# A change to a kernel

A Trainium2 kernel in Tile. Each change is traced through the code before it is run; then its result is given, and at the end why.

## The inputs

From the reference program:

~~~python
D_MODEL = 1024
BATCH = 1
SEQ = 512
DEPTH = 1
HG_HEADS = 8
HG_DK = 128
HG_DV = 128
HG_WIDTH = HG_HEADS * HG_DK
HG_VWIDTH = HG_HEADS * HG_DV
HG_CHUNK = 64
NSA_HEADS = 16
NSA_KV = 4
NSA_GROUP = NSA_HEADS // NSA_KV
NSA_DH = 64
NSA_WIDTH = NSA_HEADS * NSA_DH
NSA_KVW = NSA_KV * NSA_DH
CMP_LEN = 32
CMP_STRIDE = 16
CMP_HIDDEN = 256
SEL_BLOCK = 64
SEL_TOPK = 16
WINDOW = 512
Q_BLOCK = 64
ROPE_THETA = 500000.0
ROPE_DIM = NSA_DH // 4
D_FF = 4 * D_MODEL
PLE_DIM = 256
EPS = 1e-6
NEG = -1e30
IN_SIZES = [HG_WIDTH, HG_WIDTH, HG_VWIDTH, HG_VWIDTH,
            NSA_WIDTH, 6 * NSA_KVW, 3 * NSA_HEADS,
            D_MODEL, D_MODEL]
N_IN = int(sum(IN_SIZES))
SPLIT_POINTS = [int(v) for v in np.cumsum(IN_SIZES)[:-1]]
kernel_name = "hybrid_hgrn2_nsa_sandwich_block"
_drawn_inputs = setup_inputs
def setup_inputs(seed: int = 0) -> dict:
    key = jax.random.key(seed)
    k = jax.random.split(key, 24)
    f32 = jnp.float32
    nrm = lambda kk, shape, sc: jax.random.normal(kk, shape, f32) * sc
    gain = lambda kk, n: 1.0 + 0.05 * jax.random.normal(kk, (DEPTH, n), f32)
    return {
        "x": nrm(k[0], (BATCH, SEQ, D_MODEL), 1.0),
        "p": nrm(k[1], (DEPTH, BATCH, SEQ, PLE_DIM), 1.0),
        "w_in": nrm(k[2], (DEPTH, D_MODEL, N_IN), D_MODEL ** -0.5),
        "w_branch_a": nrm(k[3], (DEPTH, HG_VWIDTH, D_MODEL), HG_VWIDTH ** -0.5),
        "w_branch_b": nrm(k[4], (DEPTH, NSA_WIDTH, D_MODEL), NSA_WIDTH ** -0.5),
        "w_out": nrm(k[5], (DEPTH, D_MODEL, D_MODEL), D_MODEL ** -0.5),
        "norm_pre_mix": gain(k[6], D_MODEL),
        "norm_post_mix": gain(k[7], D_MODEL),
        "norm_pre_mlp": gain(k[8], D_MODEL),
        "norm_post_mlp": gain(k[9], D_MODEL),
        "hg_lb_logits": nrm(k[10], (DEPTH + 1, HG_WIDTH), 0.5),
        "hg_gnorm": gain(k[11], HG_DV),
        "cmp_pe_k": nrm(k[12], (DEPTH, CMP_LEN, NSA_DH), 0.1),
        "cmp_pe_v": nrm(k[13], (DEPTH, CMP_LEN, NSA_DH), 0.1),
        "cmp_wk1": nrm(k[14], (DEPTH, CMP_LEN * NSA_DH, CMP_HIDDEN), (CMP_LEN * NSA_DH) ** -0.5),
        "cmp_wk2": nrm(k[15], (DEPTH, CMP_HIDDEN, NSA_DH), CMP_HIDDEN ** -0.5),
        "cmp_wv1": nrm(k[16], (DEPTH, CMP_LEN * NSA_DH, CMP_HIDDEN), (CMP_LEN * NSA_DH) ** -0.5),
        "cmp_wv2": nrm(k[17], (DEPTH, CMP_HIDDEN, NSA_DH), CMP_HIDDEN ** -0.5),
        "w_up": nrm(k[18], (DEPTH, D_MODEL, D_FF), D_MODEL ** -0.5),
        "w_down": nrm(k[19], (DEPTH, D_FF, D_MODEL), D_FF ** -0.5),
        "w_ple": nrm(k[20], (DEPTH, PLE_DIM, D_MODEL), PLE_DIM ** -0.5),
        "w_ple_gate": nrm(k[21], (DEPTH, D_MODEL, D_MODEL), D_MODEL ** -0.5),
        "norm_ple": gain(k[22], D_MODEL),
    }
def setup_inputs(seed=0):
    import zlib
    import numpy as np
    out = dict(_drawn_inputs(seed))
    spreads = {}
    factors = {'cmp_pe_k': 8.0}
    for name, (base, spread) in spreads.items():
        noise = np.random.default_rng([zlib.crc32(name.encode()), seed]).standard_normal(out[name].shape)
        drawn = base * np.exp(spread * noise) if base else spread * noise
        out[name] = jnp.asarray(drawn.astype(out[name].dtype))
    for name, factor in factors.items():
        out[name] = (out[name] * factor).astype(out[name].dtype)
    return out
~~~

## The kernel

This version passes the check below.

~~~python
from contextlib import ExitStack
import concourse.bass as bass
import concourse.tile as tile
from concourse import mybir
from concourse._compat import with_exitstack
import concourse._compat as _compat
def _warn_once_fixed(msg, *args, **kwargs):
    pass
_compat.warn_once_per_call_stack = _warn_once_fixed
_compat.log.warn_once_per_call_stack = _warn_once_fixed
try:
    import concourse.bass as _b
    _b.log.warn_once_per_call_stack = _warn_once_fixed
except Exception:
    pass
FT = mybir.dt.float32
FR = mybir.dt.float32r
BF = mybir.dt.bfloat16
U8 = mybir.dt.uint8
AF = mybir.ActivationFunctionType
OP = mybir.AluOpType
AX = mybir.AxisListType
PSUM = bass.MemoryType.PSUM
DRAM = bass.MemoryType.DRAM
T = 512
D = 1024
NT = 4
NK = 8
EPS = 1e-6
HG = 8
LEVELS = [1, 2, 4, 8, 16, 32, 64]
C_KC, C_VC, C_KS, C_VS, C_KW, C_VW = (5120 + 256 * i for i in range(6))
C_NQ, C_GATE, C_GA, C_GB = 4096, 6656, 6704, 7728
@with_exitstack
def hybrid_layer(ctx: ExitStack, tc: tile.TileContext, x, p, w_in, w_branch_a, w_branch_b, w_out,
                 norm_pre_mix, norm_post_mix, norm_pre_mlp, norm_post_mlp, hg_lb_logits, hg_gnorm,
                 cmp_pe_k, cmp_pe_v, cmp_wk1, cmp_wk2, cmp_wv1, cmp_wv2, w_up, w_down, w_ple,
                 w_ple_gate, norm_ple, c_ident, c_rope, c_masks, c_causal, c_cmask, out):
    nc = tc.nc
    pe, act, dve, pool, sp = nc.tensor, nc.scalar, nc.vector, nc.gpsimd, nc.sync
    x, p, out = x[0], p[0, 0], out[0]
    w_in, w_branch_a, w_branch_b, w_out = w_in[0], w_branch_a[0], w_branch_b[0], w_out[0]
    w_up, w_down, w_ple, w_ple_gate = w_up[0], w_down[0], w_ple[0], w_ple_gate[0]
    cmp_pe, cmp_w1, cmp_w2 = ((cmp_pe_k[0], cmp_pe_v[0]), (cmp_wk1[0], cmp_wv1[0]),
                              (cmp_wk2[0], cmp_wv2[0]))
    const = ctx.enter_context(tc.tile_pool(name="const", bufs=1))
    wpool = [tc.alloc_tile_pool(name="wts", bufs=3, side="right")]
    scr = ctx.enter_context(tc.tile_pool(name="scr", bufs=1, space=DRAM))
    def row_bcast(ap, n):
        return bass.AP(tensor=ap.tensor, offset=ap.offset, ap=[[0, 128], [1, n]])
    def k_rows(w, r0, nk, c0, n):
        return w[r0:r0 + nk * 128, c0:c0 + n].rearrange("(k p) c -> p k c", p=128)
    ident = const.tile([128, 128], FT, name="ident")
    identr = const.tile([128, 128], FR, name="identr")
    identb = const.tile([128, 128], BF, name="identb")
    half = const.tile([128, 4], FT, name="half")
    dve.memset(half, -0.5)
    def split(hi, lo, src, lo_eng=None):
        act.copy(hi, src)
        (lo_eng or dve).tensor_sub(lo, src, hi)
    rec, marks = [], []
    def mark(m, w=1.0):
        marks.append((m.ins, w + (marks[-1][1] if marks else 0.0)))
    def spread(scale=1.0):
        n = len(rec)
        for i, ins in enumerate(rec):
            pos = i / n * scale * marks[-1][1] if marks else 0
            after = next((a for a, w in marks if w >= pos), None)
            if after is not None and i:
                tc.add_manual_dep(ins, after.name, mybir.DependencyInfo(
                    mybir.DependencyClass.NoSync, mybir.DependencyReason.DATA), reason="spread")
        rec.clear()
        marks.clear()
    def mm3(ps, lh, ll, rh, rl, first, last):
        rec.append(pe.matmul(ps, lh, rh, start=first, stop=False).ins)
        pe.matmul(ps, lh, rl, start=False, stop=False)
        pe.matmul(ps, ll, rh, start=False, stop=last)
    lo_eng = [dve]
    wcount = [0]
    def weights(parts, shape):
        a, b = shape
        wts = wpool[wcount[0] % len(wpool)]
        wcount[0] += 1
        raw = wts.tile([128, 1024], FT, name="raw", tag="raw", bufs=2 if wts is wpool[0] else 1)[:, :a * b].rearrange(
            "p (a b) -> p a b", a=a)
        for src, (p0, p1), (a0, a1), (c0, c1) in parts:
            sp.dma_start(raw[p0:p1, a0:a1, c0:c1], src)
        hi = wts.tile([128, 1024], FR, name="whi", tag="whi")[:, :a * b].rearrange(
            "p (a b) -> p a b", a=a)
        lo = wts.tile([128, 1024], FR, name="wlo", tag="wlo")[:, :a * b].rearrange(
            "p (a b) -> p a b", a=a)
        split(hi, lo, raw, lo_eng[0])
        return hi, lo
    def w_simple(w, r0, nk, c0, n):
        return weights([(k_rows(w, r0, nk, c0, n), (0, 128), (0, nk), (0, n))], (nk, n))
    def job_t(w, c0, mov, psp, m=128):
        hi, lo = w_simple(w, 0, NK, c0, m)
        ps = psp.tile([128, 512], FT, name="ps", tag="main")
        for k in range(NK):
            mm3(ps[:m], hi[:, k], lo[:, k], mov[0][:, k], mov[1][:, k], k == 0, k == NK - 1)
        return ps
    def job_n(chunks, stat, psp, evac):
        for t in range(NT):
            ps = psp.tile([128, 512], FT, name="ps", tag="main")
            for k in range(NK):
                hi, lo = chunks[k // 4]
                s = slice(t * 128, t * 128 + 128)
                pe_first, pe_last = k == 0, k == NK - 1
                o = ps[:, :256]
                rec.append(pe.matmul(o, stat[0][:, k, s], hi[:, k % 4], start=pe_first, stop=False).ins)
                pe.matmul(o, stat[0][:, k, s], lo[:, k % 4], start=False, stop=False)
                pe.matmul(o, stat[1][:, k, s], hi[:, k % 4], start=False, stop=pe_last)
            evac(t, ps[:, :256])
    def n_chunks(w, cols):
        res = []
        for r in range(2):
            parts, c = [], 0
            for c0, n in cols:
                parts.append((k_rows(w, r * 512, 4, c0, n), (0, 128), (0, 4), (c, c + n)))
                c += n
            res.append(weights(parts, (4, c)))
        return res
    def rstd(dst, ss, eps, pool_):
        m = pool_.tile(list(ss.shape), FT, name="ms", tag="ms")
        dve.tensor_scalar(m, ss, 1.0 / D, eps, op0=OP.mult, op1=OP.add)
        pool.tensor_tensor(dst, m, half[:, :ss.shape[1]], op=OP.pow)
    def transpose4(psp, srcs, tag="tr"):
        ps = psp.tile([128, 512], FT, name="tr", tag=tag)
        for i, s in enumerate(srcs):
            pe.transpose(ps[:, i * 128:(i + 1) * 128], s, ident)
        return ps
    ut_pool = tc.alloc_tile_pool(name="ut", reuse_waits="tile", bufs=1)
    uh = ut_pool.tile([128, NK, 512], FR, name="uh")
    ul = ut_pool.tile([128, NK, 512], FR, name="ul")
    mainp = tc.alloc_tile_pool(name="mainp", reuse_waits="tile", bufs=2, space=PSUM)
    with tc.tile_pool(name="pre", reuse_waits="tile", bufs=2) as pre, \
            tc.tile_pool(name="prep", reuse_waits="tile", bufs=2, space=PSUM) as prep:
        xs = [pre.tile([128, D], FT, name="xt", bufs=4) for _ in range(NT)]
        wn = pre.tile([8, 128], FT, name="wn", bufs=1)
        wcol = pre.tile([128, 8], FT, name="wcol", bufs=1)
        sp.dma_start(xs[0], x[0:128])
        sp.dma_start(ident, c_ident)
        sp.dma_start(wn, norm_pre_mix[0].rearrange("(k c) -> k c", c=128))
        first_chunks = n_chunks(w_in, [(C_KS, 128), (C_VS, 128)])
        for t in range(1, NT):
            sp.dma_start(xs[t], x[t * 128:(t + 1) * 128])
        act.copy(identr, ident)
        dve.tensor_copy(identb, ident)
        pw_ = prep.tile([128, 512], FT, name="tr", tag="tr")
        pe.transpose(pw_[:, :8], wn, ident[:8, :8])
        dve.tensor_copy(wcol, pw_[:, :8])
        for t in range(NT):
            sq = pre.tile([128, D], FT, name="sq")
            ss = pre.tile([128, 1], FT, name="ss")
            rs = pre.tile([128, 1], FT, name="rs")
            act.activation(sq, xs[t], AF.Square, accum_out=ss)
            rstd(rs, ss, EPS, pre)
            un = pre.tile([128, D], FT, name="un")
            dve.tensor_scalar(un, xs[t], rs, None, op0=OP.mult)
            for g in range(2):
                ps = transpose4(prep, [un[:, (4 * g + i) * 128:(4 * g + i + 1) * 128] for i in range(4)])
                for i in range(4):
                    k = 4 * g + i
                    src, s = ps[:, i * 128:i * 128 + 128], slice(t * 128, t * 128 + 128)
                    act.activation(uh[:, k, s], src, AF.Copy, scale=wcol[:, k:k + 1])
                    dve.scalar_tensor_tensor(ul[:, k, s], src, wcol[:, k:k + 1], uh[:, k, s].bitcast(FT),
                                             op0=OP.mult, op1=OP.subtract)
    gA_d = scr.tile([8, 128, 512], FT, name="gA_d")
    gB_d = scr.tile([8, 128, 512], FT, name="gB_d")
    yh_d = scr.tile([128, 8, 512], FT, name="yh_d")
    yl_d = scr.tile([128, 8, 512], FT, name="yl_d")
    def gate_tanh(c0, dst, pl, m0, m1):
        for m in range(m0, m1):
            pb = job_t(w_in, c0 + m * 128, (uh, ul), mainp)
            tg = pl.tile([128, 512], FT, name="gt", tag="gt")
            act.activation(tg, pb, AF.Tanh, scale=0.5)
            act.dma_start(dst[m], tg)
    ns_keep = tc.alloc_tile_pool(name="nsk", reuse_waits="tile", bufs=1, side="right")
    bd = ns_keep.tile([128, 4, 64], FT, name="bd")
    pool.memset(bd, 0.0)
    vch = ns_keep.tile([128, 4, 128], FR, name="vch")
    gate = ns_keep.tile([128, NT, 48], FT, name="gate")
    cmask = ns_keep.tile([128, NT, 32], FT, name="cmask")
    sp.dma_start(cmask, c_cmask.rearrange("(t p) n -> p t n", p=128))
    valid = ns_keep.tile([128, NT], FT, name="valid")
    dve.memset(valid, 1.0)
    dve.tensor_scalar(valid[:, 0:1], cmask[:, 0, 0:1], 0.0, None, op0=OP.is_equal)
    rope = ns_keep.tile([128, NT, 32], FT, name="rope")
    sp.dma_start(rope, c_rope.rearrange("(t p) n -> p t n", p=128))
    causal = ns_keep.tile([128, 128], BF, name="causal")
    cf = ns_keep.tile([128, 128], FT, name="cf")
    sp.dma_start(cf, c_causal)
    dve.tensor_copy(causal, cf)
    cp = tc.alloc_tile_pool(name="cp", reuse_waits="tile", bufs=1)
    prp = tc.alloc_tile_pool(name="prp", reuse_waits="tile", bufs=2, space=PSUM)
    def main_ps():
        return mainp.tile([128, 512], FT, name="ps", tag="main")
    def cmp_ps():
        return prp.tile([128, 512], FT, name="cps", tag="cp")
    pets = []
    for b in range(2):
        pet = cp.tile([128, 16], FT, name=f"pet{b}")
        pen = cp.tile([16, 128], FT, name="pen")
        sp.dma_start(pen, cmp_pe[b].rearrange("(j two) d -> j (two d)", two=2))
        pp = cmp_ps()
        pe.transpose(pp[:, :16], pen, ident[:16, :16])
        act.copy(pet, pp[:, :16])
        pets.append(pet)
    def cmp_load(b):
        kcd = [cp.tile([128, 512], FT, name=f"kcd{g}", bufs=2) for g in range(4)]
        for gp in range(2):
            ps = job_t(w_in, (C_KC, C_VC)[b] + gp * 128, (uh, ul), mainp)
            for j in range(2):
                src = ps[j * 64:j * 64 + 64]
                act.copy(kcd[2 * gp + j][0:64], src)
                dve.tensor_copy(kcd[2 * gp + j][64:128, 0:511], src[:, 1:512])
        return kcd
    def cmp_core(b, kcd):
        pet = pets[b]
        ph = cmp_ps()
        for a in range(2):
            xh = cp.tile([128, 8, 4, 32], FR, name="xh", bufs=2)
            xl = cp.tile([128, 8, 4, 32], FR, name="xl", bufs=2)
            for g in range(4):
                xf = cp.tile([128, 8, 32], FT, name="xf", bufs=2)
                pool.memset(xf[:, :, 31:32], 0.0)
                kv = kcd[g].rearrange("p (n j two) -> p j n two", j=8, two=2)
                dve.tensor_add(xf[:, :, 0:31], kv[:, :, a:a + 31, 0],
                               pet[:, 8 * a:8 * a + 8, None].to_broadcast([128, 8, 31]))
                split(xh[:, :, g], xl[:, :, g], xf)
            for c in range(2):
                hi, lo = w_simple(cmp_w1[b], (2 * a + c) * 512, 4, 0, 256)
                for k in range(4):
                    J = 4 * c + k
                    mm3(ph[:, :256], xh[:, J].rearrange("p g n -> p (g n)"),
                        xl[:, J].rearrange("p g n -> p (g n)"), hi[:, k], lo[:, k],
                        a == 0 and J == 0, a == 1 and J == 7)
        return ph
    def cmp_out(b, ph):
        hx = cp.tile([128, 256], FT, name="hx")
        act.copy(hx, ph[:, :256])
        ht = cp.tile([128, 256], FT, name="ht")
        act.activation(ht, hx, AF.Square)
        dve.tensor_scalar(ht, ht, 0.044715, 1.0, op0=OP.mult, op1=OP.add)
        dve.tensor_mul(ht, ht, hx)
        act.activation(ht, ht, AF.Tanh, scale=0.7978845608028654)
        dve.scalar_tensor_tensor(ht, ht, 1.0, hx, op0=OP.add, op1=OP.mult)
        pt = cmp_ps()
        for i in range(2):
            pe.transpose(pt[:, i * 128:i * 128 + 128], ht[:, i * 128:i * 128 + 128], ident)
        hT = cp.tile([128, 2, 128], FT, name="hT")
        act.copy(hT, pt[:, :256].rearrange("p (a b) -> p a b", a=2))
        w2 = cp.tile([128, 2, 128], FT, name="w2")
        for i in range(2):
            sp.dma_start(w2[:, :, i * 64:i * 64 + 64],
                         cmp_w2[b].rearrange("(k p) c -> p k c", p=128))
        po = cmp_ps()
        if b == 0:
            for i in range(2):
                pe.matmul(po[:, :128], w2[:, i], hT[:, i], start=(i == 0), stop=(i == 1))
            pov = po[:, :128].rearrange("p (g n) -> p g n", g=4)
            for j in range(2):
                act.activation(bd[j * 64:j * 64 + 64, :, j * 32:j * 32 + 32],
                               pov[j * 64:j * 64 + 64], AF.Copy, scale=0.5)
        else:
            for g in range(4):
                for i in range(2):
                    pe.matmul(po[:32, g * 64:g * 64 + 64], hT[:, i, g * 32:g * 32 + 32],
                              w2[:, i, 0:64], start=(i == 0), stop=(i == 1))
            vc = cp.tile([32, 4, 64], FT, name="vc")
            act.activation(vc, po[:32, :256].rearrange("p (g d) -> p g d", g=4), AF.Copy, scale=0.5)
            for r in range(0, 128, 32):
                act.copy(vch[r:r + 32, :, 0:64], vc)
                dve.tensor_sub(vch[r:r + 32, :, 64:128], vc, vch[0:32, :, 0:64])
    def gate_job():
        pg = job_t(w_in, C_GATE, (uh, ul), mainp, m=48)
        gt = cp.tile([48, 512], FT, name="gt")
        act.activation(gt, pg[:48], AF.Tanh, scale=0.5)
        pp = cmp_ps()
        for t in range(NT):
            pe.transpose(pp[:, t * 48:t * 48 + 48], gt[:, t * 128:t * 128 + 128], ident[:48, :48])
        dve.tensor_scalar(gate, pp[:, :192].rearrange("p (t n) -> p t n", t=4), 1.0, None, op0=OP.add)
        dve.tensor_mul(gate[:, :, 0:16], gate[:, :, 0:16],
                       valid[:, :, None].to_broadcast([128, 4, 16]))
    ns = tc.alloc_tile_pool(name="ns", reuse_waits="tile", bufs=2, side="right")
    def rope_apply(xn, t, H):
        c = rope[:, t, None, 0:16].to_broadcast([128, H, 16])
        s1 = rope[:, t, None, 16:24].to_broadcast([128, H, 8])
        s2 = rope[:, t, None, 24:32].to_broadcast([128, H, 8])
        a = ns.tile([128, H, 16], FT, name="ra", tag=f"ra{H}")
        b = ns.tile([128, H, 16], FT, name="rb", tag=f"rb{H}")
        pool.tensor_mul(a, xn[:, :, 0:16], c)
        pool.tensor_mul(b[:, :, 0:8], xn[:, :, 8:16], s1)
        pool.tensor_mul(b[:, :, 8:16], xn[:, :, 0:8], s2)
        pool.tensor_add(a, a, b)
        return a
    trp = [prp, "tr"]
    def tr_r(srcs):
        ps = trp[0].tile([128, 512], FR, name="trr", tag=trp[1])
        for i, s in enumerate(srcs):
            pe.transpose(ps[:, i * 128:(i + 1) * 128], s, identr)
        return ps
    def kv_job(pr, ck, cv, kdst, vdst, chunks=None):
        KH, KL, V = [], [], vdst
        st = ns.tile([128, 2, NT, 2, 128], FR, name="stage", bufs=1)
        hn, ln = st[:, 0], st[:, 1]
        def evac(t, ps):
            kn = ns.tile([128, 2, 64], FT, name="knat")
            act.copy(kn, ps[:, 0:128].rearrange("p (g d) -> p g d", g=2))
            ra = rope_apply(kn, t, 2)
            dve.tensor_copy(kn[:, :, 0:16], ra)
            k2 = kn[:, :, None, :].to_broadcast([128, 2, 2, 64])
            h2 = hn[:, t].rearrange("p g (a d) -> p g a d", a=2)
            act.copy(h2, k2)
            dve.tensor_sub(ln[:, t].rearrange("p g (a d) -> p g a d", a=2), k2, h2)
            for j in range(2):
                s = ps[:, 128 + j * 64:192 + j * 64]
                split(V[j][:, t, 0:64], V[j][:, t, 64:128], s)
        job_n(chunks or n_chunks(w_in, [(ck + pr * 128, 128), (cv + pr * 128, 128)]),
              (uh, ul), mainp, evac)
        for j in range(2):
            for src, dst, e in ((hn, KH, 0), (ln, KL, 1)):
                ps = tr_r([src[:, t, j] for t in range(NT)])
                kt = kdst[2 * j + e]
                if e:
                    act.copy(kt, ps.bitcast(FT))
                else:
                    dve.tensor_copy(kt, ps)
                dst.append(kt)
        return KH, KL, V
    def q_job(g):
        return q_rest(*q_main(g))
    def q_main(g):
        qsn = ns.tile([128, NT, 4, 128], FR, name="stage", bufs=1)
        qn = ns.tile([128, NT, 256], FT, name="qn", bufs=1)
        def evac(t, ps):
            act.activation(qn[:, t], ps, AF.Copy, scale=0.125)
            q4 = qn[:, t].rearrange("p (h d) -> p h d", h=4)
            ra = rope_apply(q4, t, 4)
            act.copy(qsn[:, t, :, 0:16], ra)
            act.copy(qsn[:, t, :, 16:64], q4[:, :, 16:64])
            dve.tensor_sub(qsn[:, t, :, 64:80], ra, qsn[:, t, :, 0:16])
            dve.tensor_sub(qsn[:, t, :, 80:128], q4[:, :, 16:64], qsn[:, t, :, 16:64])
        job_n(n_chunks(w_in, [(C_NQ + g * 256, 256)]), (uh, ul), mainp, evac)
        return qsn, qn
    def q_rest(qsn, qn):
        qs = [ns.tile([128, 512], FR, name="qs", tag="qs", bufs=8) for _ in range(4)]
        for h in range(4):
            ps = tr_r([qsn[:, t, h] for t in range(NT)])
            if h % 2:
                act.copy(qs[h], ps.bitcast(FT))
            else:
                dve.tensor_copy(qs[h], ps)
        qt = []
        for i in range(2):
            ps = trp[0].tile([128, 512], FT, name="trq", tag=trp[1])
            for t in range(NT):
                pe.transpose(ps[:, t * 128:t * 128 + 128], qn[:, t, i * 128:i * 128 + 128], ident)
            qq = ns.tile([128, 512], FT, name="qt", bufs=2)
            act.copy(qq, ps)
            qt.append(qq)
        return qs, qt
    def cmp_soft(g, qt):
        pc = trp[0].tile([128, 512], FT, name="pc", tag=trp[1])
        for t in range(NT):
            for i in range(2):
                o = t * 128 + i * 64
                pe.matmul(pc[:, o:o + 64], qt[i][:, t * 128:t * 128 + 128], bd[:, g],
                          start=True, stop=True)
        sc = ns.tile([128, NT, 4, 32], FT, name="sc")
        dve.tensor_add(sc, pc.rearrange("p (t h n) -> p t h n", t=4, h=4),
                       cmask[:, :, None, :].to_broadcast([128, NT, 4, 32]))
        s3 = sc.rearrange("p t h n -> p (t h) n")
        mx = ns.tile([128, 16], FT, name="cmx")
        dve.tensor_reduce(mx, s3, axis=AX.X, op=OP.max)
        dve.tensor_sub(s3, s3, mx[:, :, None].to_broadcast([128, 16, 32]))
        act.activation(s3, s3, AF.Exp)
        sm = ns.tile([128, 16], FT, name="csm")
        dve.tensor_reduce(sm, s3, axis=AX.X, op=OP.add)
        rc = ns.tile([128, 16], FT, name="crc")
        dve.reciprocal(rc, sm)
        dve.tensor_mul(rc.rearrange("p (t h) -> p t h", t=4), rc.rearrange("p (t h) -> p t h", t=4),
                       gate[:, :, 4 * g:4 * g + 4])
        pool.tensor_mul(s3, s3, rc[:, :, None].to_broadcast([128, 16, 32]))
        return sc
    def cmp_probs(sc):
        chl = []
        for t in range(NT):
            pct = trp[0].tile([128, 512], FT, name="pct", tag=trp[1])
            for h in range(4):
                pe.transpose(pct[:32, h * 128:h * 128 + 128], sc[:, t, h], ident)
            if t % 2 == 0:
                chl.append(ns.tile([128, 512], FR, name="chl", bufs=4))
            o, c = t % 2 * 64, chl[-1]
            act.copy(c[o:o + 32], pct[:32])
            dve.tensor_sub(c[o + 32:o + 64], pct[:32], c[o:o + 32])
        return chl
    def attend(g, qs, chl, kvs):
        P2, j = divmod(g, 2)
        def scores(t, br):
            KH, KL, V = kvs[br]
            q, nk = slice(t * 128, t * 128 + 128), (t + 1) * 128
            Ps, sums = [], at.tile([128, 4], FT, name="sums", bufs=4)
            for h in range(4):
                ps = nsp.tile([128, 512], FT, name="ps_s", tag="sc")
                pe.matmul(ps[:, :nk], qs[h][:, q], KH[j][:, :nk], start=True, stop=False)
                pe.matmul(ps[:, :nk], qs[h][:, q], KL[j][:, :nk], start=False, stop=False)
                mark(pe.matmul(ps[:, nk - 128:nk], identb, causal, start=False, stop=True), nk / 512)
                nm = at.tile([128, 1], FT, name="nm", bufs=6)
                dve.tensor_reduce(nm, ps[:, :nk], axis=AX.X, op=OP.max, negate=True)
                pt = at.tile([128, 512], FT, name="P", bufs=8)
                act.activation(pt[:, :nk], ps[:, :nk], AF.Exp, bias=nm, accum_out=sums[:, h:h + 1])
                Ps.append(pt)
            r = at.tile([128, 4], FT, name="r", bufs=4)
            dve.reciprocal(r, sums)
            gi = 16 * (br + 1) + 4 * g
            dve.tensor_mul(r, r, gate[:, t, gi:gi + 4])
            for h in range(4):
                if h < 3:
                    dve.tensor_scalar(Ps[h][:, :nk], Ps[h][:, :nk], r[:, h:h + 1], None, op0=OP.mult)
                else:
                    act.activation(Ps[h][:, :nk], Ps[h][:, :nk], AF.Copy, scale=r[:, h:h + 1])
            return Ps
        def values(t, br, Ps, py):
            V = kvs[br][2]
            for kt in range(t + 1):
                ps = transpose4(nsp, [Ps[h][:, kt * 128:kt * 128 + 128] for h in range(4)])
                hi = at.tile([128, 512], FR, name="pth")
                lo = at.tile([128, 512], FR, name="ptl")
                split(hi, lo, ps)
                pe.matmul(py, V[j][:, kt], hi, start=(br == 0 and kt == 0), stop=False)
                mark(pe.matmul(py, V[j][:, kt], lo, start=False, stop=False), 1.0)
        def store(t, py):
            q = slice(t * 128, t * 128 + 128)
            a, b = slice(j * 64, j * 64 + 64), slice(64 - j * 64, 128 - j * 64)
            tmp = at.tile([128, 512], FT, name="ytmp", bufs=1)
            act.activation(tmp[a], py[b], AF.Copy, scale=0.5)
            dve.scalar_tensor_tensor(tmp[a], py[a], 0.5, tmp[a], op0=OP.mult, op1=OP.add)
            yh = at.tile([128, 512], FR, name="yh", bufs=1)
            yl = at.tile([128, 512], FR, name="yl", bufs=1)
            act.copy(yh[a], tmp[a])
            pool.tensor_sub(yl[a], tmp[a], yh[a])
            for e, d, o in ((act, yh_d, yh), (pool, yl_d, yl)):
                e.dma_start(d[a, 4 * P2:4 * P2 + 4, q],
                            o.bitcast(FT)[a].rearrange("p (h t) -> p h t", h=4))
        steps = [(t, br) for t in range(NT) for br in range(2)]
        pend = scores(*steps[0])
        yield True
        for i, (t, br) in enumerate(steps):
            nxt = scores(*steps[i + 1]) if i + 1 < len(steps) else None
            if br == 0:
                py = nsp.tile([128, 512], FT, name="py", tag="py")
            values(t, br, pend, py)
            pend = nxt
            if br:
                o = t % 2 * 64
                pe.matmul(py, vch[o:o + 64, g], chl[t // 2][o:o + 64], start=False, stop=True)
                store(t, py)
            yield True
    def together(*gens):
        live = list(gens)
        while live:
            live = [g for g in live if next(g, None) is not None]
    def ks_tiles():
        return [[ns.tile([128, 512], FR, name="kt", bufs=8) for _ in range(4)] for _ in range(2)]
    def kv_tiles(pl):
        return ([[pl.tile([128, 512], FR, name="kt", bufs=8) for _ in range(4)] for _ in range(2)],
                [[pl.tile([128, 4, 128], FR, name="V", bufs=4) for _ in range(2)] for _ in range(2)])
    kv_dst = [kv_tiles(ns)]
    def kv(pr, br, chunks=None):
        return kv_job(pr, (C_KS, C_KW)[br], (C_VS, C_VW)[br], kv_dst[pr][0][br], kv_dst[pr][1][br], chunks)
    gp = tc.alloc_tile_pool(name="gp", reuse_waits="tile", bufs=2)
    k0 = kv(0, 0, first_chunks)
    kcd = cmp_load(0)
    vcd = cmp_load(1)
    k1 = kv(0, 1)
    ph = cmp_core(0, kcd)
    gate_job()
    q0, qt0 = q_job(0)
    cmp_out(0, ph)
    ph = cmp_core(1, vcd)
    gate_tanh(C_GB, gB_d, gp, 0, 1)
    sc0 = cmp_soft(0, qt0)
    q1, qt1 = q_job(1)
    gate_tanh(C_GB, gB_d, gp, 1, 2)
    cmp_out(1, ph)
    c0 = cmp_probs(sc0)
    sc1 = cmp_soft(1, qt1)
    gate_tanh(C_GB, gB_d, gp, 2, 3)
    c1 = cmp_probs(sc1)
    gate_tanh(C_GB, gB_d, gp, 3, 4)
    gp.release()
    cp.release()
    prp.release()
    kv2 = tc.alloc_tile_pool(name="kv2", reuse_waits="tile", bufs=1)
    kv_dst.append(kv_tiles(kv2))
    trp[:] = [mainp, "main"]
    nsp = tc.alloc_tile_pool(name="nsp", reuse_waits="tile", bufs=2, space=PSUM)
    at = gp = tc.alloc_tile_pool(name="at", reuse_waits="tile", bufs=2, side="right")
    lo_eng[0] = pool
    rec.clear()
    def advance(a, na, b=None, nb=0):
        for i in range(max(na, nb)):
            if i < na:
                next(a, None)
            if i < nb:
                next(b, None)
    a0 = attend(0, q0, c0, (k0, k1))
    advance(a0, 6)
    kb = kv(1, 0)
    gate_tanh(C_GB, gB_d, gp, 4, 5)
    spread(1)
    a1 = attend(1, q1, c1, (k0, k1))
    advance(a0, 4, a1, 6)
    kb = kb, kv(1, 1)
    gate_tanh(C_GB, gB_d, gp, 5, 6)
    q2 = q_main(2)
    spread(1)
    q2, qt2 = q_rest(*q2)
    c2 = cmp_probs(cmp_soft(2, qt2))
    a2 = attend(2, q2, c2, kb)
    advance(a1, 4, a2, 6)
    gate_tanh(C_GB, gB_d, gp, 6, 7)
    gate_tanh(C_GB, gB_d, gp, 7, 8)
    q3 = q_main(3)
    spread(1)
    q3, qt3 = q_rest(*q3)
    c3 = cmp_probs(cmp_soft(3, qt3))
    a3 = attend(3, q3, c3, kb)
    advance(a2, 4, a3, 6)
    gate_tanh(C_GA, gA_d, gp, 0, 1)
    gate_tanh(C_GA, gA_d, gp, 1, 2)
    spread(1)
    advance(a3, 4)
    gate_tanh(C_GA, gA_d, gp, 2, 3)
    gate_tanh(C_GA, gA_d, gp, 3, 4)
    spread(1)
    lo_eng[0] = dve
    kv2.release()
    at.release()
    nsp.release()
    ns.release()
    ns_keep.release()
    yt_pool = tc.alloc_tile_pool(name="yt", reuse_waits="tile", bufs=1, side="right")
    yah = yt_pool.tile([128, 8, 512], FR, name="yah")
    yal = yt_pool.tile([128, 8, 512], FR, name="yal")
    hg = tc.alloc_tile_pool(name="hg", reuse_waits="tile", bufs=2)
    hgp = tc.alloc_tile_pool(name="hgp", reuse_waits="tile", bufs=3, space=PSUM)
    lbl = hg.tile([16, 128], FT, name="lbl", bufs=1)
    sp.dma_start(lbl, hg_lb_logits.rearrange("l (h c) -> (l h) c", c=128))
    lbp = hgp.tile([128, 512], FT, name="lbp", tag="misc")
    pe.transpose(lbp[:, :16], lbl, ident[:16, :16])
    lbt = hg.tile([128, 16], FT, name="lbt", bufs=1)
    dve.tensor_copy(lbt, lbp[:, :16])
    lbd = hg.tile([128, 8], FT, name="lbd", bufs=1)
    dve.tensor_sub(lbd, lbt[:, 0:8], lbt[:, 8:16])
    act.activation(lbd, lbd, AF.Tanh, scale=0.5)
    lba = hg.tile([128, 8], FT, name="lba", bufs=1)
    lbb = hg.tile([128, 8], FT, name="lbb", bufs=1)
    lbn = hg.tile([128, 8], FT, name="lbn", bufs=1)
    dve.tensor_scalar(lba, lbd, -0.25, 0.25, op0=OP.mult, op1=OP.add)
    dve.tensor_scalar(lbb, lbd, 0.25, 0.75, op0=OP.mult, op1=OP.add)
    dve.tensor_scalar(lbn, lba, -1.0, None, op0=OP.mult)
    masks = hg.tile([128, 448], U8, name="masks", bufs=1)
    maskf = wpool[0].tile([128, 1024], FT, name="raw", tag="raw", bufs=2)[:, :448]
    sp.dma_start(maskf, c_masks)
    dve.tensor_copy(masks, maskf)
    gnr = hg.tile([128, 128], FT, name="gnr", bufs=1)
    sp.dma_start(gnr, row_bcast(hg_gnorm, 128))
    dve.tensor_scalar(gnr, gnr, 0.5, None, op0=OP.mult)
    ATs = []
    for i in range(2):
        at = hg.tile([128, 4, 128], FT, name=f"at{i}", bufs=1)
        pool.memset(at, 0.0)
        ATs.append(at)
    def hgrn_main(pr):
        v = hg.tile([128, NT, 256], FT, name="v")
        job_n(n_chunks(w_in, [(2048 + pr * 256, 256)]), (uh, ul), mainp,
              lambda t, ps: act.copy(v[:, t], ps))
        g2 = hg.tile([128, NT, 256], FT, name="g2")
        def evac_g(t, ps):
            tg = hg.tile([128, 256], FT, name="tg")
            act.activation(tg, ps, AF.Tanh, scale=0.5)
            dve.scalar_tensor_tensor(tg, tg, 1.0, ps, op0=OP.add, op1=OP.mult)
            pool.tensor_mul(g2[:, t].rearrange("p (j c) -> p j c", j=2),
                            tg.rearrange("p (j c) -> p j c", j=2),
                            gnr[:, None, :].to_broadcast([128, 2, 128]))
        job_n(n_chunks(w_in, [(3072 + pr * 256, 256)]), (uh, ul), mainp, evac_g)
        heads = []
        for j in range(2):
            h = 2 * pr + j
            pf = job_t(w_in, 1024 + h * 128, (uh, ul), mainp)
            th = hg.tile([128, 512], FT, name="th")
            act.activation(th, pf, AF.Tanh, scale=0.5)
            f = hg.tile([128, 512], FT, name="f", bufs=4)
            dve.tensor_scalar(f, th, lba[:, h:h + 1], lbb[:, h:h + 1], op0=OP.mult, op1=OP.add)
            ks = hg.tile([128, 512], FT, name="ks", bufs=4)
            dve.tensor_scalar(ks, th, lbn[:, h:h + 1], lba[:, h:h + 1], op0=OP.mult, op1=OP.add)
            pq = job_t(w_in, h * 128, (uh, ul), mainp)
            tq = hg.tile([128, 512], FT, name="tq")
            act.activation(tq, pq, AF.Tanh, scale=0.5)
            q0 = hg.tile([128, 512], FT, name="q0", bufs=4)
            dve.scalar_tensor_tensor(q0, tq, 1.0, pq, op0=OP.add, op1=OP.mult)
            qp = hg.tile([128, 512], FT, name="qp", bufs=4)
            pool.tensor_mul(qp, q0, f)
            heads.append((f, ks, q0, qp))
        return heads, v, g2
    def hgrn_head(h, f, ks, q0, qp, v, g2):
        j = h % 2
        at = ATs[j]
        def second(ap, b):
            return ap.rearrange("p (n two b) -> p n two b", two=2, b=b)[:, :, 1, :]
        def level(l):
            b = LEVELS[l]
            ps = hgp.tile([128, 4, 64], FT, name="lev", tag="lev", bufs=3)
            for c in range(4):
                s = slice(c * 128, c * 128 + 128)
                pe.matmul(ps[:, c].rearrange("p (n b) -> p n b", b=b), ks[:, s], second(qp[:, s], b),
                          start=True, stop=True)
            return ps
        def place(l, ps):
            b = LEVELS[l]
            if b >= 32:
                for s0 in range(0, 128, 2 * b):
                    act.copy(at[s0:s0 + b, :, s0 + b:s0 + 2 * b],
                             ps[s0:s0 + b, :, s0 // 2:s0 // 2 + b])
                return
            dst = at.rearrange("p c (n two b) -> p c n two b", two=2, b=b)[:, :, :, 1, :]
            m = masks[:, 128 + 64 * l:192 + 64 * l].rearrange("p (n b) -> p n b", b=b)
            dve.copy_predicated(dst, m[:, None].to_broadcast([128, 4, 64 // b, b]),
                                ps.rearrange("p c (n b) -> p c n b", b=b))
        pd = hgp.tile([128, 4, 128], FT, name="lev0", tag="lev", bufs=3)
        for c in range(4):
            pe.matmul(pd[:, c], ks[:, c * 128:c * 128 + 128], q0[:, c * 128:c * 128 + 128],
                      start=True, stop=True)
        dve.copy_predicated(at, masks[:, None, 0:128].to_broadcast([128, 4, 128]), pd)
        p0 = None
        tot = f
        for l, b in enumerate(LEVELS):
            p1 = level(l)
            nb = 512 // (2 * b)
            tv = tot.rearrange("p (n two) -> p n two", two=2)
            qv = qp.rearrange("p (n two b) -> p n two b", two=2, b=b)[:, :, 1, :]
            kv = ks.rearrange("p (n two b) -> p n two b", two=2, b=b)[:, :, 0, :]
            dve.tensor_mul(qv, qv, tv[:, :, 0:1].to_broadcast([128, nb, b]))
            pool.tensor_mul(kv, kv, tv[:, :, 1:2].to_broadcast([128, nb, b]))
            nt_ = hg.tile([128, nb], FT, name=f"tot{b}")
            dve.tensor_mul(nt_, tv[:, :, 0], tv[:, :, 1])
            tot = nt_
            if l:
                place(l - 1, p0)
            p0 = p1
            yield True
        place(len(LEVELS) - 1, p0)
        pk = hgp.tile([128, 512], FT, name="pk", tag="misc")
        for c in range(3):
            pe.transpose(pk[:, c * 128:c * 128 + 128], ks[:, c * 128:c * 128 + 128], ident)
        yield True
        kn = hg.tile([128, 384], FT, name="kn")
        act.copy(kn, pk[:, :384])
        vj = v[:, :, j * 128:(j + 1) * 128]
        pu = hgp.tile([128, 512], FT, name="pu", tag="misc")
        for c in range(3):
            pe.matmul(pu[:, c * 128:c * 128 + 128], kn[:, c * 128:c * 128 + 128], vj[:, c],
                      start=True, stop=True)
        yield True
        S = hg.tile([128, 3, 128], FT, name="S")
        act.copy(S[:, 0], pu[:, 0:128])
        for c in range(1, 3):
            dve.scalar_tensor_tensor(S[:, c], S[:, c - 1], tot[:, c:c + 1],
                                     pu[:, c * 128:c * 128 + 128], op0=OP.mult, op1=OP.add)
        po = hgp.tile([128, 512], FT, name="po", tag="misc")
        for c in range(4):
            s = slice(c * 128, c * 128 + 128)
            pe.matmul(po[:, s], at[:, c], vj[:, c], start=True, stop=(c == 0))
            if c:
                pe.matmul(po[:, s], qp[:, s], S[:, c - 1], start=False, stop=True)
        yield True
        sq = hg.tile([128, 512], FT, name="hsq")
        act.activation(sq, po, AF.Square)
        ss = hg.tile([128, 4], FT, name="ss")
        dve.tensor_reduce(ss, sq.rearrange("p (c d) -> p c d", c=4), axis=AX.X, op=OP.add)
        ms = hg.tile([128, 4], FT, name="hms")
        dve.tensor_scalar(ms, ss, 1.0 / 128, EPS * 512.0, op0=OP.mult, op1=OP.add)
        rs = hg.tile([128, 4], FT, name="hrs")
        pool.tensor_tensor(rs, ms, half, op=OP.pow)
        yield True
        gr = hg.tile([128, 4, 128], FT, name="gr")
        pool.tensor_mul(gr, g2[:, :, j * 128:(j + 1) * 128],
                        rs[:, :, None].to_broadcast([128, 4, 128]))
        y = hg.tile([128, 4, 128], FT, name="y")
        dve.tensor_mul(y, po.rearrange("p (c d) -> p c d", c=4), gr)
        yield True
        py = transpose4(hgp, [y[:, c] for c in range(4)], tag="misc")
        split(yah[:, h], yal[:, h], py)
    for pr in range(4):
        heads, v, g2 = hgrn_main(pr)
        live = [hgrn_head(2 * pr + j, *heads[j], v, g2) for j in range(2)]
        while live:
            live = [g for g in live if next(g, None) is not None]
    gate_tanh(C_GA, gA_d, hg, 4, 8)
    hgp.release()
    hg.release()
    ut_pool.release()
    yb_pool = ctx.enter_context(tc.tile_pool(name="yb", reuse_waits="tile", bufs=1))
    hpool = ctx.enter_context(tc.tile_pool(name="hp", reuse_waits="tile", bufs=1))
    h1 = hpool.tile([128, NT, D], FT, name="h1")
    facc = hpool.tile([128, NT, D], FT, name="facc")
    wpool.append(tc.alloc_tile_pool(name="wtx", reuse_waits="tile", bufs=3))
    mg = tc.alloc_tile_pool(name="mg", reuse_waits="tile", bufs=1)
    mgh = mg.tile([128, 8, 512], FR, name="mgh")
    mgl = mg.tile([128, 8, 512], FR, name="mgl")
    ybh = yb_pool.tile([128, 8, 512], FR, name="ybh", tag="yh")
    ybl = yb_pool.tile([128, 8, 512], FR, name="ybl", tag="yl")
    for k in range(8):
        sp.dma_start(ybh[:, k].bitcast(FT), yh_d[:, k])
        sp.dma_start(ybl[:, k].bitcast(FT), yl_d[:, k])
    wb = w_branch_b.rearrange("(a j k p) c -> j p a k c", a=2, j=2, p=64)
    with tc.tile_pool(name="mm", reuse_waits="tile", bufs=2, side="right") as mm:
        for m in range(8):
            ta = mm.tile([128, 512], FT, name="ta")
            pool.dma_start(ta, gA_d[m])
            tb = mm.tile([128, 512], FT, name="tb")
            pool.dma_start(tb, gB_d[m])
            hi, lo = weights([(wb[j, :, a, :, m * 128:(m + 1) * 128], (j * 64, j * 64 + 64),
                               (4 * a, 4 * a + 4), (0, 128)) for j in range(2) for a in range(2)],
                             (8, 128))
            pb = mainp.tile([128, 512], FT, name="ps", tag="main")
            for k in range(NK):
                mm3(pb, hi[:, k], lo[:, k], ybh[:, k], ybl[:, k], k == 0, k == NK - 1)
            dve.scalar_tensor_tensor(tb, tb, 1.0, pb, op0=OP.add, op1=OP.mult)
            pa = job_t(w_branch_a, m * 128, (yah, yal), mainp)
            dve.scalar_tensor_tensor(ta, ta, 1.0, pa, op0=OP.add, op1=OP.mult)
            dve.tensor_add(tb, tb, ta)
            split(mgh[:, m], mgl[:, m], tb)
    mainp.release()
    yt_pool.release()
    tp = ctx.enter_context(tc.tile_pool(name="tp", reuse_waits="tile", bufs=2, space=PSUM))
    vh = yb_pool.tile([128, NK, 512], FR, name="vh", tag="yh")
    vl = yb_pool.tile([128, NK, 512], FR, name="vl", tag="yl")
    def row(pool_, w, name):
        r = pool_.tile([128, D], FT, name=name, bufs=1)
        pool.dma_start(r, row_bcast(w, D))
        return r
    def to_t(src, t, hi, lo):
        for g in range(2):
            ps = transpose4(tp, [src[:, (4 * g + i) * 128:(4 * g + i + 1) * 128] for i in range(4)])
            s = (slice(None), slice(4 * g, 4 * g + 4), slice(t * 128, t * 128 + 128))
            split(hi[s], lo[s], ps.rearrange("p (k t) -> p k t", k=4))
    def proj_n(w, stat, nk, evac):
        for c in range(2):
            ch = [w_simple(w, kk * 128, 2, c * 512, 512) for kk in range(0, nk, 2)]
            for t in range(NT):
                ps = tp.tile([128, 512], FT, name="acc", tag="acc", bufs=3)
                s = slice(t * 128, t * 128 + 128)
                for k in range(nk):
                    hi, lo = ch[k // 2]
                    pe.matmul(ps, stat[0][:, k, s], hi[:, k % 2], start=(k == 0), stop=False)
                    pe.matmul(ps, stat[0][:, k, s], lo[:, k % 2], start=False, stop=False)
                    pe.matmul(ps, stat[1][:, k, s], hi[:, k % 2], start=False, stop=(k == nk - 1))
                evac(c, t, ps)
    def halves(ap):
        return [ap[:, 0:512], ap[:, 512:1024]]
    def sumsq(pl, src, dst):
        sq = pl.tile([128, 512], FT, name="sqs", bufs=1)
        act.activation(sq, src, AF.Square, accum_out=dst)
    def rms(pl, ss, eps):
        a = pl.tile([128, 1], FT, name="rsa")
        b = pl.tile([128, 1], FT, name="rsb")
        r = pl.tile([128, 1], FT, name="rsr")
        dve.tensor_scalar(a, ss[:, 0:1], 1.0 / D, eps, op0=OP.mult, op1=OP.add)
        dve.scalar_tensor_tensor(b, ss[:, 1:2], 1.0 / D, a, op0=OP.mult, op1=OP.add)
        pool.tensor_tensor(r, b, half[:, 0:1], op=OP.pow)
        return r
    def residual(pl, zws, ss, eps, base, dst):
        r = rms(pl, ss, eps)
        for z, b, d in zip(zws, halves(base), halves(dst)):
            dve.scalar_tensor_tensor(d, z, r, b, op0=OP.mult, op1=OP.add)
    with tc.tile_pool(name="wo", reuse_waits="tile", bufs=2, side="right") as wo:
        w_post = row(wo, norm_post_mix, "w_post")
        w_pre = row(wo, norm_pre_mlp, "w_pre")
        sss = [wo.tile([128, 2], FT, name="ssz", bufs=4) for _ in range(NT)]
        def evac_o(c, t, ps):
            sumsq(wo, ps, sss[t][:, c:c + 1])
            zw = halves(facc[:, t])[c]
            dve.tensor_mul(zw, ps, halves(w_post)[c])
            if c == 0:
                return
            xt = wo.tile([128, D], FT, name="xt")
            pool.dma_start(xt, x[t * 128:(t + 1) * 128])
            residual(wo, halves(facc[:, t]), sss[t], 4 * EPS, xt, h1[:, t])
            s2 = wo.tile([128, 2], FT, name="ssh")
            for i, hh in enumerate(halves(h1[:, t])):
                sumsq(wo, hh, s2[:, i:i + 1])
            r = rms(wo, s2, EPS)
            vn = wo.tile([128, D], FT, name="vn")
            for hh, w, d in zip(halves(h1[:, t]), halves(w_pre), halves(vn)):
                dve.scalar_tensor_tensor(d, hh, r, w, op0=OP.mult, op1=OP.mult)
            to_t(vn, t, vh, vl)
        proj_n(w_out, (mgh, mgl), NK, evac_o)
    mg.release()
    pn = wpool[0].tile([128, 1024], FT, name="raw", tag="raw", bufs=2).rearrange(
        "p (t c) -> p t c", t=NT)
    sp.dma_start(pn, p.rearrange("(t q) c -> q t c", q=128))
    pq = tc.alloc_tile_pool(name="pq", reuse_waits="tile", bufs=1)
    pth = pq.tile([128, 2, 512], FR, name="pth")
    ptl = pq.tile([128, 2, 512], FR, name="ptl")
    for i in range(2):
        ps = transpose4(tp, [pn[:, t, i * 128:(i + 1) * 128] for t in range(NT)])
        split(pth[:, i], ptl[:, i], ps)
    with tc.tile_pool(name="ff", reuse_waits="tile", bufs=2, side="right") as ff:
        fhl = [[ff.tile([128, NK, 512], FR, name=f"f{e}{i}", bufs=1) for e in "hl"] for i in range(2)]
        ssf = [pq.tile([128, 2], FT, name=f"ssf{t}") for t in range(NT)]
        def up_mm(ps, wt, n0, n1):
            for k in range(NK):
                mm3(ps[:, n0:n1], wt[0][:, k], wt[1][:, k], vh[:, k, n0:n1], vl[:, k, n0:n1],
                    k == 0, k == NK - 1)
        for qd in range(4):
            fh, fl = fhl[qd % 2]
            def up_evac(m, ps):
                r = ff.tile([128, 512], FT, name="r")
                act.activation(r, ps, AF.Relu)
                act.activation(r, r, AF.Square)
                split(fh[:, m], fl[:, m], r)
            early = 4 if qd == 0 else 0
            held = []
            for m in range(early):
                wt = w_simple(w_up, 0, NK, (qd * 8 + m) * 128, 128)
                ps = tp.tile([128, 512], FT, name="up", tag="up", bufs=3)
                up_mm(ps, wt, 0, 256)
                held.append((wt, ps))
                if len(held) == 3:
                    w_, p_ = held.pop(0)
                    up_mm(p_, w_, 256, 512)
                    up_evac(m - 2, p_)
            for i, (wt, ps) in enumerate(held):
                up_mm(ps, wt, 256, 512)
                up_evac(early - len(held) + i, ps)
            for m in range(early, 8):
                wt = w_simple(w_up, 0, NK, (qd * 8 + m) * 128, 128)
                ps = tp.tile([128, 512], FT, name="up", tag="up", bufs=3)
                up_mm(ps, wt, 0, 512)
                up_evac(m, ps)
            def evac_d(c, t, ps, qd=qd):
                d = facc[:, t, c * 512:c * 512 + 512]
                if qd == 0:
                    act.copy(d, ps)
                else:
                    dve.tensor_add(d, ps, d)
                if qd == 3:
                    sumsq(ff, d, ssf[t][:, c:c + 1])
                    dve.tensor_mul(d, d, halves(w_post2)[c])
            if qd < 3:
                proj_n(w_down[qd * 1024:(qd + 1) * 1024], (fh, fl), NK, evac_d)
        w_post2 = row(pq, norm_post_mlp, "w_post2")
        def evac_d3(c, t, ps):
            evac_d(c, t, ps)
            if c == 1:
                residual(ff, halves(facc[:, t]), ssf[t], EPS, h1[:, t], h1[:, t])
                to_t(h1[:, t], t, vh2, vl2)
        vh2 = yb_pool.tile([128, NK, 512], FR, name="vh2", tag="yh")
        vl2 = yb_pool.tile([128, NK, 512], FR, name="vl2", tag="yl")
        proj_n(w_down[3072:4096], (fh, fl), NK, evac_d3)
    with tc.tile_pool(name="pl", reuse_waits="tile", bufs=2, side="right") as pl:
        pw = pl.tile([128, NT, D], FT, name="pw", bufs=1)
        w_pl = row(pl, norm_ple, "w_pl")
        proj_n(w_ple, (pth, ptl), 2,
               lambda c, t, ps: act.copy(pw[:, t, c * 512:c * 512 + 512], ps))
        sse = [pl.tile([128, 2], FT, name="sse", bufs=4) for _ in range(NT)]
        def evac_e(c, t, ps):
            tg = pl.tile([128, 512], FT, name="tg")
            act.activation(tg, ps, AF.Tanh, scale=0.5)
            d = pw[:, t, c * 512:c * 512 + 512]
            dve.scalar_tensor_tensor(d, tg, 1.0, d, op0=OP.add, op1=OP.mult)
            sumsq(pl, d, sse[t][:, c:c + 1])
            dve.tensor_mul(d, d, halves(w_pl)[c])
            if c == 1:
                o = pl.tile([128, D], FT, name="o")
                residual(pl, halves(pw[:, t]), sse[t], 4 * EPS, h1[:, t], o)
                for i in range(2):
                    sp.dma_start(out[t * 128:(t + 1) * 128, i * 512:i * 512 + 512],
                                 o[:, i * 512:i * 512 + 512])
        proj_n(w_ple_gate, (vh2, vl2), NK, evac_e)
    pq.release()
    wpool[1].release()
    wpool[0].release()
_INS = ['x', 'p', 'w_in', 'w_branch_a', 'w_branch_b', 'w_out', 'norm_pre_mix', 'norm_post_mix',
        'norm_pre_mlp', 'norm_post_mlp', 'hg_lb_logits', 'hg_gnorm', 'cmp_pe_k', 'cmp_pe_v',
        'cmp_wk1', 'cmp_wk2', 'cmp_wv1', 'cmp_wv2', 'w_up', 'w_down', 'w_ple', 'w_ple_gate',
        'norm_ple']
def _constants():
    import numpy as np
    ident = np.eye(128, dtype=np.float32)
    inv = np.asarray(500000.0 ** (-np.arange(8) * 2.0 / 16), np.float32)
    ang = np.arange(T, dtype=np.float32)[:, None] * inv[None, :]
    c, s = np.cos(ang), np.sin(ang)
    rope = np.concatenate([c, c, -s, s], axis=1).astype(np.float32)
    i = np.arange(128)
    masks = [i[:, None] == i[None, :]]
    for b in LEVELS[:5]:
        t = i[i // b % 2 == 1]
        masks.append((i[:, None] // (2 * b) == t[None, :] // (2 * b)) & (i[:, None] // b % 2 == 0))
    masks = np.concatenate(masks, axis=1).astype(np.float32)
    causal = np.where(i[None, :] <= i[:, None], 0.0, -1e30).astype(np.float32)
    n = np.arange(32)
    cmask = np.where((n[None, :] * 16 + 31 <= np.arange(T)[:, None]) & (n[None, :] < 31),
                     0.0, -1e30).astype(np.float32)
    cmask[:, 31] = -2e30
    return {'c_ident': ident, 'c_rope': rope, 'c_masks': masks, 'c_causal': causal, 'c_cmask': cmask}
def kernel(**inputs):
    import numpy as _np
    import concourse.bacc as _bacc
    import concourse.tile as _tile
    from concourse import mybir as _mybir
    from concourse.bass_utils import run_bass_kernel_spmd as _run
    nc = _bacc.Bacc("TRN2", target_bir_lowering=False, num_devices=1)
    arrays, args = {}, []
    for name, a in [(n, inputs[n]) for n in _INS] + list(_constants().items()):
        a = _np.ascontiguousarray(a)
        arrays[f"in_{name}_dram"] = a
        args.append(nc.dram_tensor(f"in_{name}_dram", a.shape, _mybir.dt.from_np(a.dtype), kind="ExternalInput").ap())
    args.append(nc.dram_tensor("out_0_dram", (1, T, D), _mybir.dt.float32, kind="ExternalOutput").ap())
    with _tile.TileContext(nc, schedule_with_timeline_sim=True) as tc:
        hybrid_layer(tc, *args)
    r = _run(nc, [arrays], core_ids=[0])
    return r.results[0]["out_0_dram"]
~~~

## The check

Each version is built for the chip and then run in the instruction-level simulator with its race detector on. The run must end, and the outputs must be finite and agree with the reference within bounds. A version can fail by a data race, a semaphore race, a deadlock, NaN or inf, wrong values, a read of memory that it has not written, or a refusal by the build. The simulator fills memory that was never written with NaN and refuses most reads of bytes that still belong to an earlier tile. Tile gives a tile its slot at its first write; tiles of one tag take their slots in the order in which the code first writes them, while other ready work may be reordered; a deadlock over slots is found when the kernel is built. The race detector takes semaphore waits and drains, with what follows from them, as order. Queue order serves between TensorE's matmuls and transposes, except in the row-tile case below; on another engine it does not order a compute instruction's write after an earlier compute instruction's read, whatever the distance. It also counts as data races, when nothing orders them, two engines on one PSUM bank and 32-partition quadrant, reads included; two matmuls from different row tiles of one tiling mode into one bank and quadrant; and two Pool instructions in which different Q7 cores both read or both write the same 16 partitions, the cores being counted from each operand's start partition. A wait on an engine's compute instruction covers its earlier compute instructions. Most reads of SBUF or PSUM bytes last written under another tensor's name are refused, padding included.

## Change 1, to the kernel above

~~~diff
--- before.py
+++ after.py
@@ -477,18 +477,14 @@
     ph = cmp_core(0, kcd)
     gate_job()
     q0, qt0 = q_job(0)
+    gate_tanh(C_GB, gB_d, gp, 0, 1)
     cmp_out(0, ph)
     ph = cmp_core(1, vcd)
-    gate_tanh(C_GB, gB_d, gp, 0, 1)
+    gate_tanh(C_GB, gB_d, gp, 1, 2)
     sc0 = cmp_soft(0, qt0)
-    q1, qt1 = q_job(1)
-    gate_tanh(C_GB, gB_d, gp, 1, 2)
+    gate_tanh(C_GB, gB_d, gp, 2, 3)
     cmp_out(1, ph)
     c0 = cmp_probs(sc0)
-    sc1 = cmp_soft(1, qt1)
-    gate_tanh(C_GB, gB_d, gp, 2, 3)
-    c1 = cmp_probs(sc1)
-    gate_tanh(C_GB, gB_d, gp, 3, 4)
     gp.release()
     cp.release()
     prp.release()
@@ -507,33 +503,36 @@
                 next(b, None)
     a0 = attend(0, q0, c0, (k0, k1))
     advance(a0, 6)
+    q1 = q_main(1)
     kb = kv(1, 0)
-    gate_tanh(C_GB, gB_d, gp, 4, 5)
+    gate_tanh(C_GB, gB_d, gp, 3, 4)
     spread(1)
+    q1, qt1 = q_rest(*q1)
+    c1 = cmp_probs(cmp_soft(1, qt1))
     a1 = attend(1, q1, c1, (k0, k1))
     advance(a0, 4, a1, 6)
     kb = kb, kv(1, 1)
-    gate_tanh(C_GB, gB_d, gp, 5, 6)
+    gate_tanh(C_GB, gB_d, gp, 4, 5)
     q2 = q_main(2)
     spread(1)
     q2, qt2 = q_rest(*q2)
     c2 = cmp_probs(cmp_soft(2, qt2))
     a2 = attend(2, q2, c2, kb)
     advance(a1, 4, a2, 6)
+    gate_tanh(C_GB, gB_d, gp, 5, 6)
     gate_tanh(C_GB, gB_d, gp, 6, 7)
-    gate_tanh(C_GB, gB_d, gp, 7, 8)
     q3 = q_main(3)
     spread(1)
     q3, qt3 = q_rest(*q3)
     c3 = cmp_probs(cmp_soft(3, qt3))
     a3 = attend(3, q3, c3, kb)
     advance(a2, 4, a3, 6)
+    gate_tanh(C_GB, gB_d, gp, 7, 8)
     gate_tanh(C_GA, gA_d, gp, 0, 1)
-    gate_tanh(C_GA, gA_d, gp, 1, 2)
     spread(1)
     advance(a3, 4)
+    gate_tanh(C_GA, gA_d, gp, 1, 2)
     gate_tanh(C_GA, gA_d, gp, 2, 3)
-    gate_tanh(C_GA, gA_d, gp, 3, 4)
     spread(1)
     lo_eng[0] = dve
     kv2.release()
@@ -698,7 +697,7 @@
         live = [hgrn_head(2 * pr + j, *heads[j], v, g2) for j in range(2)]
         while live:
             live = [g for g in live if next(g, None) is not None]
-    gate_tanh(C_GA, gA_d, hg, 4, 8)
+    gate_tanh(C_GA, gA_d, hg, 3, 8)
     hgp.release()
     hg.release()
     ut_pool.release()
~~~

### Trace

1. Hunks in order.
   - First hunk: `gate_tanh` GB rows 0, 1 and 2 now run before `gp.release()`. `q_job(1)`, `cmp_soft(1, qt1)`, `cmp_probs(sc1)` and GB row 3 leave this phase. Touched: `mainp` tag "main", `prp` tags "cp" and "tr", and `ns` tags "stage", "qn", "qs", "qt", "sc" and "chl".
   - Second hunk: `q1 = q_main(1)` comes before `kb = kv(1, 0)`. `q_rest(*q1)`, `cmp_soft` and `cmp_probs` follow `spread(1)`, using `trp = [mainp, "main"]`. GB rows 3 to 7 and GA rows 0 to 2 shift by one call.
   - Third hunk: the final `gate_tanh(C_GA, ..., 4, 8)` becomes `3, 8`.

2. Are all gate rows still written? GB gets 0, 1, 2 in the first phase, then 3, 4, 5, 6 and 7, eight rows. GA gets 0, then 1 and 2, then 3 to 7 from the last call, eight rows. The merge loop reads `gA_d[m]` and `gB_d[m]` for m = 0..7, and each has one writer. This closes.

3. Are the operands of the moved work alive? `cmp_soft(1, ...)` reads `bd`, `cmask` and `gate`, all in `ns_keep`. `bd` is filled by `cmp_out(0, ph)` and `gate` by `gate_job()`, both earlier. `ns_keep.release()` comes at the end of the attention phase. `uh` and `ul` live until `ut_pool.release()`. `prp` is released, but `trp[:]` was already switched to `mainp` before the moved calls. The names `q1` and `qt1` are bound before `attend(1, q1, c1, ...)`. This closes.

4. Do the other rotating tags hold? "qs" has 8 slots: q0 takes 4 and q1 takes 4. q2's tiles reuse q0's after `advance(a0, 4, ...)`. "qt" has 2 slots; qt0 was last read in `cmp_soft(0, qt0)`, so qt1 can follow. "chl" has 4 slots, two tiles per group: c0 and c1 fill them, and c2 is made after the code that finishes a0. "qn" has 1 slot; group 0's last read is in `q_rest`, inside `q_job(0)`. These close.

5. The "stage" tag. `q_main` has `qsn = ns.tile([128, NT, 4, 128], FR, name="stage", bufs=1)`, and `kv_job` has `st = ns.tile([128, 2, NT, 2, 128], FR, name="stage", bufs=1)`. Both hold 2048 elements, 8192 bytes per partition. Are they one tag despite different variable names? The explicit name decides: `ssf{t}` makes four simultaneously live tiles in a bufs=1 pool from one comprehension, which only works if the tag follows `name`. So there is one slot for both.

6. Usage of that slot in the old order: each `q_job` or `kv` call wrote and drained its stage tile before the next one. `q_main(2)` and `q_main(3)` were followed by their `q_rest` with no kv between. In the new order:
   - `q_main(1)`: evac t=0..3 writes `qsn`, taking the slot.
   - `kv(1, 0)`: evac t=0 runs `act.copy(h2, k2)` into `st`, which needs the slot.
   - `gate_tanh(..., 3, 4)`.
   - `q_rest(*q1)`: `tr_r([qsn[:, t, h] for t in range(NT)])` holds the last reads of `qsn`.

   Does `qsn` get freed before `st` must be written?

7. Could the scheduler pull `q_rest`'s transposes ahead of kv's evacuation? They write `ps = trp[0].tile(...)` with `trp = [mainp, "main"]`, a two-slot tag whose tiles are first written in code order. Between `q_main(1)`'s four "main" tiles and this one stand kv(1,0)'s four job_n tiles, its four `tr_r` tiles and one gate tile. kv's `tr_r` transposes read `hn` and `ln`, which are views of `st`. They cannot run until `st` is written.

8. Cycle: the write of `st` waits for release of `qsn`. That release waits for `q_rest`'s transposes. These need a "main" tile ordered after kv's `tr_r` tiles. Those transposes wait for data in `st`. Nothing outside the loop frees the slot, for no other "stage" slot exists. A different `spread` result cannot help, since it only adds ordering edges.

9. Could `a0`, advanced 6 steps before, break it? It reads k0, k1, q0 and c0 and touches no "stage" tile. The cycle stands.

10. Remaining places: `spread(1)` now also counts `q_main(1)`'s recorded matmuls. Its marks come from a0, issued earlier, so its edges point forward in the code. Pool sizes are unchanged, because the same tags and shapes remain, so no space question arises.

11. Weighing: one fault was found, and it is certain on every schedule. The single "stage" slot is held by `qsn` across `kv(1, 0)`, which needs it, while the draining reads are ordered behind kv's own transposes. The build should report a deadlock over slots before any simulation. Everything else closed.

Verdict before the run: it deadlocks (chance of passing: 3 in 100).

### Result

The version deadlocked.

~~~text
DeadlockException: Deadlock detected!
Tile stage_2072 (needed by I-2121, InstTensorCopy from kernel.py::314) is waiting for a slot of tag 'stage' (without tag= or offset=, a tile's tag is its name) of pool 'ns' (bufs=1); all of that tag's slots are held by stage_1914.
Tile knat_2192 (needed by I-2193, InstTensorCopy from kernel.py::309) is waiting for a slot of tag 'knat' (without tag= or offset=, a tile's tag is its name) of pool 'ns' (bufs=2); all of that tag's slots are held by knat_2112, knat_2152.
Tile raw_3223 (needed by I-3224, InstDMACopy from kernel.py::87) is waiting for a slot of tag 'raw' (without tag= or offset=, a tile's tag is its name) of pool 'wts' (bufs=2); all of that tag's slots are held by raw_3181, raw_3217.
Tile whi_3183 (needed by I-3185, InstTensorCopy from kernel.py::59) is waiting for a slot of tag 'whi' (without tag= or offset=, a tile's tag is its name) of pool 'wts' (bufs=3); all of that tag's slots are held by whi_2273, whi_2986, whi_2993.
If the tiles on a line above must be live at the same time, raise bufs= for their tag or give some of them another tag.
  line 922, in kernel: with _tile.TileContext(nc, schedule_with_timeline_sim=True) as tc:
~~~

## Trying a fix

Steps 5 to 8 found it. `stage_1914` is `qsn` of `q_main(1)`, and `stage_2072` is `st` of `kv(1, 0)`, needed by `act.copy(h2, k2)` at line 314. The held `knat_2112` and `knat_2152` follow from that; the `raw` and `whi` waits are likely the weight queue behind.

~~~diff
--- before.py
+++ after.py
@@ -504,6 +504,6 @@
     a0 = attend(0, q0, c0, (k0, k1))
     advance(a0, 6)
+    kb = kv(1, 0)
     q1 = q_main(1)
-    kb = kv(1, 0)
     gate_tanh(C_GB, gB_d, gp, 3, 4)
     spread(1)
~~~

`kv(1, 0)` now drains `st` through its own `tr_r` before `qsn` is first written, and only a gate call and `spread(1)` stand before `q_rest`, the pattern that groups 2 and 3 already use. Tags, shapes and `bufs` stay the same, so no space total moves. The remaining risk is a second fault hidden by the deadlock, in group 1's later softmax or its reuse of `qt`, `sc` and `chl`; their counts close. Chance of passing: 92 in 100.

The patched version passed the check.

The run confirms that `kv(1, 0)` ahead of `q_main(1)` cures the deadlock for the check; no run on a chip was made. Only the change's order of those two calls is given up. The hunks passed together, so none is proven alone. The forecast's "the pattern that groups 2 and 3 already use" is inexact: there the gate calls precede `q_main`, and `spread(1)` alone precedes `q_rest`. No other split needs mending.

## Why change 1 failed

The deciding rule is the check's: tiles of one tag are first written in code order, and while every slot of the tag is held, a new tile must wait until an earlier one is free. A single slot therefore cannot serve a second tile if the first one's last reads stand behind work that needs the second.

Before the change, `q_job(1)` ran `q_main` and `q_rest` back to back, and `q_main(2)` and `q_main(3)` had no kv call before their `q_rest`.

On a chip. The build stops while the instructions are being ordered, so no program exists and nothing reaches a chip.

The trace in hindsight. The forecast before the run was right. Steps 5 to 8 decided it, and they hold: 4·4·128 = 2·4·2·128 = 2048 elements, 8192 bytes, and four `job_n` tiles, four `tr_r` tiles and one gate tile stand before the first `q_rest` tile. The message settles step 5's inference that the tag follows the name. Steps 2, 3 and 4 also fit the patched version, which keeps `q_rest(*q1)` after the switch of `trp`. The trace named no second fault, and none showed.

To carry over. When a call is moved between the two halves of a split producer, list the tags, by name, whose tiles the first half leaves live, with the slots that they leave free. Then check whether the moved call needs more slots of one of them than are free, while the second half's reads that would free one wait behind that call, through data or through another tag's order.
